# A change to a kernel

A Trainium2 kernel in Tile for eight cores. Each change is traced through the code before it is run; then its result is given, and at the end why.

## The inputs

From the reference program:

~~~python
D_MODEL = 1024
BATCH = 1
SEQ = 1024
DEPTH = 1
CTX_LEN = 256
GRID_W = 64
D_RNN = 1024
N_LRU_BLOCKS = 16
LRU_BLOCK = D_RNN // N_LRU_BLOCKS
CONV_W = 4
LRU_C = 8.0
N_HEADS = 16
HEAD_DIM = 64
D_NA = N_HEADS * HEAD_DIM
WIN_R = 8
WIN_C = 16
QBLK_C = 16
KBLK_C = 32
ROPE_BASE = 10000.0
N_EXPERTS = 16
D_EXPERT = 2048
EC_CAPACITY = 2
IN_SIZES = (D_RNN, D_RNN, D_NA, D_NA, D_NA, D_MODEL, D_MODEL)
N_IN = sum(IN_SIZES)
EPS = 1e-6
NEG_INF = -1e30
kernel_name = 'hybrid_rglru_natten_ecmoe_dit_layer'
_drawn_inputs = setup_float32
def setup_float32(seed: int = 0) -> dict:
    key = jax.random.key(0)
    ks = jax.random.split(key, 24)
    f32 = jnp.float32
    def nrm(k, shape, fan_in):
        return jax.random.normal(k, shape, f32) * (fan_in ** -0.5)
    def small(k, shape):
        return 0.02 * jax.random.normal(k, shape, f32)
    u = jax.random.uniform(ks[14], (DEPTH, 2, D_RNN), f32, minval=0.9, maxval=0.999)
    p = u ** (1.0 / LRU_C)
    lam = jnp.log(p) - jnp.log1p(-p)
    return {
        'x': jax.random.normal(ks[0], (BATCH, SEQ, D_MODEL), f32),
        'c': jax.random.normal(ks[1], (BATCH, D_MODEL), f32),
        'ctx': jax.random.normal(ks[2], (BATCH, CTX_LEN, D_MODEL), f32),
        'c_ctx': jax.random.normal(ks[3], (D_MODEL,), f32),
        'w_mod': nrm(ks[4], (DEPTH, D_MODEL, 6 * D_MODEL), D_MODEL),
        'b_mod': small(ks[5], (DEPTH, 6 * D_MODEL)),
        'w_in': nrm(ks[6], (DEPTH, D_MODEL, N_IN), D_MODEL),
        'b_in': small(ks[7], (DEPTH, N_IN)),
        'conv_w': nrm(ks[8], (DEPTH, CONV_W, D_RNN), CONV_W),
        'conv_b': small(ks[9], (DEPTH, D_RNN)),
        'lru_wa': nrm(ks[10], (DEPTH, 2, N_LRU_BLOCKS, LRU_BLOCK, LRU_BLOCK), LRU_BLOCK),
        'lru_ba': small(ks[11], (DEPTH, 2, D_RNN)),
        'lru_wi': nrm(ks[12], (DEPTH, 2, N_LRU_BLOCKS, LRU_BLOCK, LRU_BLOCK), LRU_BLOCK),
        'lru_bi': small(ks[13], (DEPTH, 2, D_RNN)),
        'lru_lambda': lam,
        'na_rpb': 0.1 * jax.random.normal(ks[15], (DEPTH, N_HEADS, 2 * WIN_R - 1, 2 * WIN_C - 1), f32),
        'w_proj_rnn': nrm(ks[16], (DEPTH, D_RNN, D_MODEL), D_RNN),
        'w_proj_na': nrm(ks[17], (DEPTH, D_NA, D_MODEL), D_NA),
        'w_out': nrm(ks[18], (DEPTH, D_MODEL, D_MODEL), D_MODEL),
        'w_router': nrm(ks[19], (DEPTH, D_MODEL, N_EXPERTS), D_MODEL),
        'w_exp_gate': nrm(ks[20], (DEPTH, N_EXPERTS, D_MODEL, D_EXPERT), D_MODEL),
        'w_exp_up': nrm(ks[21], (DEPTH, N_EXPERTS, D_MODEL, D_EXPERT), D_MODEL),
        'w_exp_down': nrm(ks[22], (DEPTH, N_EXPERTS, D_EXPERT, D_MODEL), D_EXPERT),
        'final_norm': 1.0 + small(ks[23], (D_MODEL,)),
    }
def setup_float32(seed=0):
    import zlib
    import numpy as np
    out = dict(_drawn_inputs(seed))
    spreads = {}
    factors = {'lru_ba': 22.211, 'lru_bi': 8.0, 'na_rpb': 23.407, 'final_norm': 8.725}
    for name, (base, spread) in spreads.items():
        noise = np.random.default_rng([zlib.crc32(name.encode()), seed]).standard_normal(out[name].shape)
        drawn = base * np.exp(spread * noise) if base else spread * noise
        out[name] = __import__('jax').numpy.asarray(drawn.astype(out[name].dtype))
    for name, factor in factors.items():
        out[name] = (out[name] * factor).astype(out[name].dtype)
    return out
def setup_inputs():
    return {k: jnp.asarray(v).astype(jnp.bfloat16) for k, v in setup_float32(0).items()}
~~~

## The kernel

This version passes the check below. Parts that the changes do not touch are left out, as marked.

~~~python
from contextlib import ExitStack
import ml_dtypes
import numpy as np
import concourse.bass as bass
from concourse import mybir
from concourse.kernels.custom_comms.mesh import (
    tile_mesh_allgather_device,
    tile_mesh_alltoall_device,
    tile_mesh_reducescatter_device,
)
F32 = mybir.dt.float32
BF16 = mybir.dt.bfloat16
AF = mybir.ActivationFunctionType
ALU = mybir.AluOpType
AX = mybir.AxisListType
GROUPS = [list(range(8))]
KS = (0, 8, 24, 32)
TY = (0, 1, 1, 2)
ALL3 = ("core_a", "core_b", "hbm")
def input_shard_spec():
    return {
        "conv_w": (None, None, ALL3),
        "conv_b": (None, ALL3),
        "lru_wa": (None, None, ALL3, None, None),
        "lru_ba": (None, None, ALL3),
        "lru_wi": (None, None, ALL3, None, None),
        "lru_bi": (None, None, ALL3),
        "lru_lambda": (None, None, ALL3),
        "na_rpb": (None, ALL3, None, None),
        "w_exp_gate": (None, ALL3, None, None),
        "w_exp_up": (None, ALL3, None, None),
        "w_exp_down": (None, ALL3, None, None),
    }
def _tables():
    bf = ml_dtypes.bfloat16
    ident = np.eye(128, dtype=np.float32)
    rot = np.zeros((128, 128), np.float32)
    for g in range(4):
        for i in range(16):
            rot[g * 32 + 16 + i, g * 32 + i] = -1.0
            rot[g * 32 + i, g * 32 + 16 + i] = 1.0
    tri = (np.arange(128)[:, None] < np.arange(128)[None, :]).astype(np.float32)
    cst = np.concatenate([ident, rot, tri], axis=1).astype(bf)
    t = np.arange(1024)
    inv = 10000.0 ** (-np.arange(16, dtype=np.float64) / 16)
    ang = np.zeros((64, 1024))
# ... lines 47 to 74 left out
def kernel(tc, ins, outs):
    nc = tc.nc
    V, S, G, T, SP = nc.vector, nc.scalar, nc.gpsimd, nc.tensor, nc.sync
# ... lines 78 to 84 left out
    rpb_d = nc.dram_tensor("rpb_pad", [1, 1088], BF16)
    tw_d = nc.dram_tensor("tw_scr", [16, 3 * 38 * 32], BF16)
    xg_d = nc.dram_tensor("xg_scr", [1024, 1024], BF16)
    def mms(out_ap, pairs):
        n = len(pairs)
        for i, (l, r) in enumerate(pairs):
            T.matmul(out_ap, lhsT=l, rhs=r, start=(i == 0), stop=(i == n - 1))
# ... lines 92 to 96 left out
    ):
        def psS(name="psS"):
            return PS.tile([128, 2, 512], F32, name=name, tag="S", bufs=2)
        def psM(shape, dt=F32, name="psM"):
            return PS.tile(shape, dt, name=name, tag="mm", bufs=3)
        def ps1(shape, dt=F32, name="ps1"):
            return PS.tile(shape, dt, name=name, tag="sm", bufs=1)
        def flat(ap):
            return ap.rearrange("p a b -> p (a b)")
        cnt = [0]
        def at(kb, shape, dt=BF16, name="t", bufs=None):
            cnt[0] += 1
            kw = {} if bufs is None else {"bufs": bufs, "tag": name}
            nm = f"{name}_{cnt[0]}" if bufs is None else name
            return M.tile(shape, dt, name=nm, offset=int(kb * 1024), **kw)
        SLOTS = [8 * i for i in range(8)] + [98 + 8 * i for i in range(5)] + [64 + 8 * i for i in range(4)]
        def warm(n):
            pw_ = ps1([128, 384], name="warm")
            for _ in range(n):
                T.matmul(pw_[:], lhsT=ident, rhs=cst[:], start=True, stop=True)
        def slot(i):
            return at(SLOTS[i], [128, 8, 512], name="w")
        cst = K.tile([128, 384], BF16, name="cst")
# ... lines 120 to 122 left out
        prm = K.tile([128, 24], F32, name="prm")
        prm2 = K.tile([128, 6], F32, name="prm2")
        mod1 = K.tile([128, 8, 4], F32, name="mod1")
        mod2 = K.tile([128, 8, 4], F32, name="mod2")
        yrT = K.tile([128, 8, 128], BF16, name="yrT")
        ynT = K.tile([128, 8, 128], BF16, name="ynT")
        sgT = K.tile([128, 8, 256], BF16, name="sgT")
        wrt = K.tile([128, 8, 16], BF16, name="wrt")
        ones = K.tile([128, 128], BF16, name="ones")
        V.memset(ones[:], 1.0)
        if True:
            prmb = K.tile([128, 24], BF16, name="prmb")
            prmm = K.tile([128, 6], BF16, name="prmm")
            ccb = K.tile([128, 8, 2], BF16, name="ccb")
# ... lines 137 to 159 left out
            epst = K.tile([128, 1], F32, name="epst")
            V.memset(epst[:], 1e-6)
            def xload(i):
                src = ins["x"][0, i * 128:(i + 1) * 128, :] if i < 8 else ins["ctx"][0, (i - 8) * 128:(i - 7) * 128, :]
                SP.dma_start(out=xraw[i][:], in_=src)
            for i in range(4):
# ... lines 166 to 184 left out
            def wload(s):
                SP.dma_start(out=win[:, :, s, :], in_=winv[:, :, s, bass.ds(pid * 128, 128)])
            wload(1)
            for g in range(2):
                ps_ = slice(64 * g, 64 * g + 64)
                SP.dma_start(out=lw[ps_, 0:2, 64 * g:64 * g + 64], in_=ins["lru_wa"][0, :, g].rearrange("d i j -> i d j"))
                SP.dma_start(out=lw[ps_, 2:4, 64 * g:64 * g + 64], in_=ins["lru_wi"][0, :, g].rearrange("d i j -> i d j"))
# ... lines 192 to 202 left out
            for half in range(2):
                for ty in range(3):
                    off = 1216 * ty + 32 * (4 if half == 0 else 0)
                    for h in range(2):
                        src = bass.AP(tw_d, off + 480 * h, [[32, 8], [3648, 16], [1, 384]])
# ... lines 208 to 219 left out
            def eload(key, t_):
                e, part, a, b = key
                if part == "d":
                    src = ins["w_exp_down"][0, e].rearrange("(k p) d -> p k d", p=128)[:, 8 * b:8 * b + 8, 512 * a:512 * a + 512]
                else:
                    nm = "w_exp_gate" if part == "g" else "w_exp_up"
                    src = ins[nm][0, e].rearrange("(j p) f -> p j f", p=128)[:, :, 512 * a:512 * a + 512]
                SP.dma_start(out=t_[:], in_=src)
                echunks[key] = t_
# ... lines 229 to 234 left out
            CSLOT = [6, 7] + list(range(8, 17)) + list(range(0, 6)) + [6, 7] + list(range(8, 13))
            def loadc(lo, hi, tok=None):
                for n in range(lo, hi):
                    t_ = slot(CSLOT[n])
                    if tok is not None:
                        G.tensor_copy(out=t_[0:1, 0, 0:1], in_=tok)
                    eload(order[n], t_)
            loadc(0, 2)
            ss = K.tile([128, 10], F32, name="ss")
            rs = K.tile([128, 10], F32, name="rs")
            sd = K.tile([128, 10], F32, name="sd")
            def stat(i):
                junk = at(118 + 2 * (i % 2), [128, 1024], name=f"junk{i % 2}", bufs=1)
                if i % 2 == 0 or i == 9:
                    S.activation(out=junk[:], in_=xraw[i][:], func=AF.Square, accum_out=ss[:, i:i + 1])
                else:
                    V.tensor_tensor_reduce(
                        out=junk[:], in0=xraw[i][:], in1=xraw[i][:], scale=1.0, scalar=0.0,
                        op0=ALU.mult, op1=ALU.add, accum_out=ss[:, i:i + 1],
                    )
            xhs = {}
            def scl(g):
                i = 2 * g
                S.activation(out=sd[:, i:i + 2], in_=ss[:, i:i + 2], func=AF.Sqrt, scale=1.0 / 1024, bias=epst[:])
                V.reciprocal(out=rs[:, i:i + 2], in_=sd[:, i:i + 2])
                for q_, eng in ((0, V), (1, V)):
                    xh = at(167, [128, 1024], name="xh", bufs=4)
                    eng.tensor_scalar(out=xh[:], in0=xraw[i + q_][:], scalar1=rs[:, i + q_:i + q_ + 1], scalar2=None, op0=ALU.mult)
                    xhs[i + q_] = xh
            def turn(g):
                for i in (2 * g, 2 * g + 1):
                    pt = psM([128, 8, 128], BF16, name="pt")
                    for j in range(8):
                        T.transpose(pt[:, j, :], xhs[i][:, j * 128:(j + 1) * 128], ident)
                    dst = xT[:, :, i * 128:(i + 1) * 128] if i < 8 else cT[:, :, (i - 8) * 128:(i - 7) * 128]
                    if i % 2 == 0:
                        V.tensor_copy(out=dst, in_=pt[:])
                    else:
                        S.copy(out=dst, in_=pt[:])
            cth = K.tile([128, 16], F32, name="cth")
            ccf = ccb[:].rearrange("p j v -> p (j v)")
            S.activation(out=cth[:], in_=ccf, func=AF.Tanh, scale=0.5)
            sqd = K.tile([128, 1], F32, name="sqd")
            S.activation(out=sqd[:], in_=epst[:], func=AF.Sqrt)
            V.scalar_tensor_tensor(out=cth[:], in0=cth[:], scalar=1.0, in1=ccf, op0=ALU.add, op1=ALU.mult)
            cs = K.tile([128, 8, 2], BF16, name="cs")
            V.tensor_scalar(out=cs[:].rearrange("p j v -> p (j v)"), in0=cth[:], scalar1=0.5, scalar2=None, op0=ALU.mult)
            V.tensor_copy(out=prm2[:], in_=prmm[:])
            for t in range(7):
# ... lines 284 to 290 left out
                if t == 4:
                    mine1 = K.tile([128, 4], F32, name="mine1")
                    pm = ps1([128, 4], name="pm")
                    for s in range(2):
                        mms(pm[:, 2 * s:2 * s + 2], [(wm[:, j, s, :], cs[:, j, :]) for j in range(8)])
                    for s in range(2):
                        S.activation(out=mine1[:, 2 * s:2 * s + 2], in_=pm[:, 2 * s:2 * s + 2], func=AF.Identity, bias=prm2[:, s:s + 1])
                    tile_mesh_allgather_device(tc, mod1[:], mine1[:], "R p f -> S p R f", replica_groups=GROUPS)
            V.tensor_scalar(out=mod1[:, :, 2:4], in0=mod1[:, :, 2:4], scalar1=1.0, scalar2=None, op0=ALU.add)
            for j in range(8):
                if j in (1, 5):
                    G.tensor_scalar(out=xT[:, j, :], in0=xT[:, j, :], scalar1=mod1[:, j, 2:3], scalar2=mod1[:, j, 0:1], op0=ALU.mult, op1=ALU.add)
                elif j == 3:
                    S.activation(out=xT[:, j, :], in_=xT[:, j, :], func=AF.Identity, scale=mod1[:, j, 2:3], bias=mod1[:, j, 0:1])
                else:
                    V.tensor_scalar(out=xT[:, j, :], in0=xT[:, j, :], scalar1=mod1[:, j, 2:3], scalar2=mod1[:, j, 0:1], op0=ALU.mult, op1=ALU.add)
            for j in range(8):
                if j % 2 == 0:
                    S.activation(out=cT[:, j, :], in_=cT[:, j, :], func=AF.Identity, scale=mod1[:, j, 3:4], bias=mod1[:, j, 1:2])
                else:
                    V.tensor_scalar(out=cT[:, j, :], in0=cT[:, j, :], scalar1=mod1[:, j, 3:4], scalar2=mod1[:, j, 1:2], op0=ALU.mult, op1=ALU.add)
            V.tensor_copy(out=prm[:, 0:18], in_=prmb[:, 0:18])
            def zmm(ps_ap, s, src, c0, n):
                mms(ps_ap, [(win[:, j, s, :], src[:, j, c0:c0 + n]) for j in range(8)])
            hb = K.tile([128, 4], F32, name="hb")
            sp4 = K.tile([128, 2], F32, name="sp4")
            nsp4 = K.tile([128, 2], F32, name="nsp4")
            bq = K.tile([128, 1], F32, name="bq")
# ... lines 319 to 336 left out
            kTr = kT[:].rearrange("p (r c) -> p r c", c=64)
            sg = at(187, [128, 8, 256], name="sg")
            hbg = K.tile([128, 2], F32, name="hbg")
            V.tensor_scalar(out=hbg[:], in0=prm[:, 5:7], scalar1=0.5, scalar2=None, op0=ALU.mult)
            yrnn = at(193, [128, 8, 128], name="yrnn")
            gts = {}
            def zev(s, src, c0, n, dst, scale=None, bias_=None, act=False):
                p = psM([128, n], name="pz")
                zmm(p[:], s, src, c0, n)
                if s == 1 or act:
                    kw = {} if scale is None else {"scale": scale}
                    S.activation(out=dst, in_=p[:], func=AF.Identity, bias=prm[:, s:s + 1] if bias_ is None else bias_, **kw)
                elif scale is None:
                    V.tensor_scalar(out=dst, in0=p[:], scalar1=prm[:, s:s + 1], scalar2=None, op0=ALU.add)
                else:
                    V.tensor_scalar(out=dst, in0=p[:], scalar1=prm[:, s:s + 1], scalar2=scale, op0=ALU.add, op1=ALU.mult)
            def qk_a(which, c):
                nat = at(167, [128, 512], name="nat", bufs=2)
                if which == 0:
                    zev(2, xT, 512 * c, 512, nat[:], 0.125, bq[:], act=True)
                else:
                    zev(3, xT, 512 * c, 512, nat[:])
                return nat
            def qk_b(which, c, nat):
                m1 = at(169, [128, 512], name="m1", bufs=2)
                m2 = at(171, [128, 512], name="m2", bufs=2)
                cs_ = slice(512 * c, 512 * c + 512)
                p2 = psM([128, 512], name="prot")
                T.matmul(p2[:], lhsT=rotm, rhs=nat[:], start=True, stop=True)
                V.tensor_tensor(out=m1[:], in0=nat[:], in1=trig[:, cs_], op=ALU.mult)
                V.tensor_tensor(out=m2[:], in0=p2[:], in1=trig[:, 1024 + 512 * c:1536 + 512 * c], op=ALU.mult)
                if which == 0:
                    for h in range(2):
                        hp = slice(64 * h, 64 * h + 64)
                        V.tensor_tensor(
                            out=qz[h][hp, c, :, ::-1, ::-1], in0=m1[hp].rearrange("p (r j c) -> p j r c", j=4, c=16),
                            in1=m2[hp].rearrange("p (r j c) -> p j r c", j=4, c=16), op=ALU.add,
                        )
                else:
                    V.tensor_tensor(out=kT[:, cs_], in0=m1[:], in1=m2[:], op=ALU.add)
            def conv(src, s0, d0, n):
                p = psM([128, n], name="pconv")
                mms(p[:], [(dg[:, k, :], src[:, s0 + k:s0 + k + n]) for k in range(4)])
                V.tensor_scalar(out=xc[:, d0:d0 + n], in0=p[:], scalar1=prm[:, 11:12], scalar2=None, op0=ALU.add)
            def lgate(gi, d):
                g_ = at((110, 105)[gi], [128, 1280], F32 if gi == 0 else BF16, name=f"gt{gi}", bufs=2)
                p = psS("pgate")
                p2 = psM([128, 256], name="pgate2")
                for c in range(2):
                    T.matmul(p[:, c, :], lhsT=lw[:, gi * 2 + d, :], rhs=xc[:, 256 * d + 512 * c:256 * d + 512 * c + 512], start=True, stop=True)
                T.matmul(p2[:], lhsT=lw[:, gi * 2 + d, :], rhs=xc[:, 256 * d + 1024:256 * d + 1280], start=True, stop=True)
                S.activation(out=g_[:, 0:1024], in_=flat(p[:]), func=AF.Tanh, scale=0.5, bias=hb[:, gi * 2 + d:gi * 2 + d + 1])
                S.activation(out=g_[:, 1024:1280], in_=p2[:], func=AF.Tanh, scale=0.5, bias=hb[:, gi * 2 + d:gi * 2 + d + 1])
                gts[d, gi] = g_
            def coef(d):
                a_ = at(120, [128, 1280], F32, name="a_", bufs=2)
                th = at(130, [128, 1280], name="th", bufs=2)
                S.activation(out=a_[:], in_=gts[d, 0][:], func=AF.Exp, scale=nsp4[:, d:d + 1], bias=nsp4[:, d:d + 1])
                S.activation(out=th[:], in_=gts[d, 0][:], func=AF.Tanh, scale=sp4[:, d:d + 1], bias=sp4[:, d:d + 1])
                G.tensor_tensor(out=gts[d, 0][:], in0=a_[:], in1=a_[:], op=ALU.mult)
                gts[d, 2], gts[d, 3] = a_, th
            def igate(d):
                V.scalar_tensor_tensor(out=gts[d, 1][:], in0=gts[d, 1][:], scalar=1.0, in1=xc[:, 256 * d:256 * d + 1280], op0=ALU.add, op1=ALU.mult)
# ... lines 400 to 402 left out
            mine2 = K.tile([128, 4], F32, name="mine2")
            pm2 = ps1([128, 4], name="pm2")
            for q_, s in enumerate((2, 3, 4, 5)):
                mms(pm2[:, q_:q_ + 1], [(wm[:, j, s, :], cs[:, j, 0:1]) for j in range(8)])
            V.tensor_tensor(out=mine2[:], in0=pm2[:], in1=prm2[:, 2:6], op=ALU.add)
            V.tensor_scalar(out=mine2[:, 2:3], in0=mine2[:, 2:3], scalar1=1.0, scalar2=None, op0=ALU.add)
            tile_mesh_allgather_device(tc, mod2[:], mine2[:], "R p f -> S p R f", replica_groups=GROUPS)
            V.tensor_scalar(out=nsp4[:], in0=sp4[:], scalar1=-4.0, scalar2=None, op0=ALU.mult)
            V.tensor_scalar(out=sp4[:], in0=sp4[:], scalar1=4.0, scalar2=None, op0=ALU.mult)
# ... lines 412 to 416 left out
            def maskadd(half):
                for ty in range(3):
                    (G if half == 0 else V).tensor_tensor(
                        out=bias[:, half, ty * 2:ty * 2 + 2, :], in0=bias[:, half, ty * 2:ty * 2 + 2, :],
                        in1=maskt[:, half, ty:ty + 1, :].broadcast_to([128, 2, 384]), op=ALU.add,
                    )
# ... lines 423 to 434 left out
            coef(1)
            V.scalar_tensor_tensor(out=gts[0, 3][:], in0=gts[0, 0][:], scalar=1.0, in1=gts[0, 3][:], op0=ALU.add, op1=ALU.mult)
            natq0 = qk_a(0, 0)
            igate(1)
            natq1 = qk_a(0, 1)
            qk_b(0, 0, natq0)
            V.scalar_tensor_tensor(out=gts[1, 3][:], in0=gts[1, 0][:], scalar=1.0, in1=gts[1, 3][:], op0=ALU.add, op1=ALU.mult)
            S.activation(out=gts[0, 3][:], in_=gts[0, 3][:], func=AF.Sqrt, scale=0.25, bias=0.0)
            zev(4, xT, 0, 512, vT[:, 0:512], act=True)
            zev(4, xT, 512, 512, vT[:, 512:1024], act=True)
            qk_b(0, 1, natq1)
            S.activation(out=gts[1, 3][:], in_=gts[1, 3][:], func=AF.Sqrt, scale=0.25, bias=0.0)
            zev(4, cT, 0, 256, vcT[:])
            V.tensor_tensor(out=gts[0, 3][:], in0=gts[0, 3][:], in1=gts[0, 1][:], op=ALU.mult)
            vTr = vT[:].rearrange("p (r c) -> p r c", c=64)
            vw = at(176, [128, 4, 512], name="vw")
            for rh in range(2):
                for j in range(4):
                    G.tensor_copy(
                        out=vw[:, j, 256 * rh:256 * rh + 256].rearrange("p (r c) -> p r c", c=32),
                        in_=vTr[:, 8 * rh:8 * rh + 8, KS[j]:KS[j] + 32],
                    )
            ygl = at(136, [128, 1024], name="ygl")
            p = psS("pyg")
            for c in range(2):
                zmm(p[:, c, :], 0, xT, 512 * c, 512)
            S.activation(out=ygl[:], in_=flat(p[:]), func=AF.Gelu_apprx_tanh, bias=prm[:, 0:1])
            def scan(d):
                a_, th, o = gts[d, 2], gts[d, 3], gts[d, 0]
                if d == 0:
                    V.tensor_tensor_scan(out=o[:], data0=a_[:], data1=th[:], initial=0.0, op0=ALU.mult, op1=ALU.add)
                else:
                    V.tensor_tensor_scan(out=o[:, ::-1], data0=a_[:, ::-1], data1=th[:, ::-1], initial=0.0, op0=ALU.mult, op1=ALU.add)
            scan(0)
            V.tensor_tensor(out=gts[1, 3][:], in0=gts[1, 3][:], in1=gts[1, 1][:], op=ALU.mult)
            vb = at(153, [128, 4, 4, 128], name="vb")
            vcb = at(157, [128, 2, 128], name="vcb")
            pt = psM([128, 2, 128], BF16, name="ptc")
            for b in range(2):
                T.transpose(pt[:, b, :], vcT[:, 128 * b:128 * b + 128], ident)
            S.copy(out=vcb[:], in_=pt[:])
            for rb in range(4):
                pt = psM([128, 4, 128], BF16, name="ptv")
                for j in range(4):
                    T.transpose(pt[:, j, :], vw[:, j, 128 * rb:128 * rb + 128], ident)
                if rb % 2 == 0:
                    S.copy(out=vb[:, rb], in_=pt[:])
                else:
                    V.tensor_copy(out=vb[:, rb], in_=pt[:])
            gq = []
            for gi in range(2):
                for c in range(2):
                    gq += [(gi, c, j) for j in range(8)]
            gst = {}
            def gate_step(n):
                for _ in range(n):
                    if not gq:
                        return
                    gi, c, j = gq.pop(0)
                    if j == 0:
                        gst["p"] = psM([128, 512], name="pgz")
                    p = gst["p"]
                    T.matmul(p[:], lhsT=win[:, j, 5 + gi, :], rhs=xT[:, j, 512 * c:512 * c + 512], start=(j == 0), stop=(j == 7))
                    if j == 7:
                        tg = at(166, [128, 512], name="tg", bufs=1)
                        S.activation(out=tg[:], in_=p[:], func=AF.Tanh, scale=0.5, bias=hbg[:, gi:gi + 1])
                        G.tensor_scalar(
                            out=sg[:, 4 * c:4 * c + 4, 128 * gi:128 * gi + 128], in0=tg[:].rearrange("p (a b) -> p a b", b=128),
                            scalar1=0.5, scalar2=0.5, op0=ALU.mult, op1=ALU.add,
                        )
            def yrnn_out():
                hs = gts[0, 2]
                G.tensor_tensor(out=hs[:, 0:1024], in0=gts[0, 0][:, 256:1280], in1=gts[1, 0][:, 0:1024], op=ALU.add)
                G.tensor_tensor(out=flat(yrnn[:]), in0=hs[:, 0:1024], in1=ygl[:], op=ALU.mult)
                tile_mesh_alltoall_device(tc, yrT[:], yrnn[:], replica_groups=GROUPS)
            st = {}
            def stA(it):
                half, j, h = it // 8, (it // 2) % 4, it % 2
                qv = qz[h][:, half, j].rearrange("p r c -> p (r c)")
                kv = kTr[:, 4 * half:4 * half + 12, KS[j]:KS[j] + 32]
                bt = bias[:, half, TY[j] * 2 + h, :]
                sc = psS("sc")
                T.matmul(sc[:, 0, 0:320], lhsT=qv, rhs=kv[:, 0:10, :], start=True, stop=False)
                T.matmul(sc[:, 1, 64:320], lhsT=qv, rhs=kcT[:], start=True, stop=True)
                T.matmul(sc[:, 1, 0:64], lhsT=qv, rhs=kv[:, 10:12, :], start=True, stop=False)
                T.matmul(sc[:, 0, 0:320], lhsT=ident, rhs=bt[:, 0:320], start=False, stop=True)
                T.matmul(sc[:, 1, 0:64], lhsT=ident, rhs=bt[:, 320:384], start=False, stop=True)
                nm = K.tile([128, 1], F32, name="nm", tag="nm", bufs=4)
                V.tensor_reduce(out=nm[:], in_=sc[:, :, 0:320], axis=AX.XY, op=ALU.max, negate=True)
                st[it] = [sc, nm, None]
            def stE(it):
                sc, nm, _ = st[it]
                P = at(158, [128, 640], name="P", bufs=3)
                sm = K.tile([128, 1], F32, name="sm", tag="sm", bufs=4)
                S.activation(out=P[:].rearrange("p (a b) -> p a b", a=2), in_=sc[:, :, 0:320], func=AF.Exp, bias=nm[:], accum_out=sm[:])
                st[it] = [P, sm, None]
            def stB(it):
                P, sm, _ = st[it]
                pt = psM([128, 640], BF16, name="ptp")
                for b in range(5):
                    T.transpose(pt[:, 128 * b:128 * b + 128], P[:, 128 * b:128 * b + 128], ident)
                PT = at(161.75, [128, 640], name="PT", bufs=3)
                if it % 4 == 0 or (it >= 9 and it % 2 == 0):
                    V.tensor_copy(out=PT[:], in_=pt[:])
                else:
                    S.copy(out=PT[:], in_=pt[:])
                st[it][2] = PT
            def stC(it):
                half, j, h = it // 8, (it // 2) % 4, it % 2
                _, sm, PT = st[it]
                ri = K.tile([128, 1], F32, name="ri", tag="ri", bufs=4)
                V.reciprocal(out=ri[:], in_=sm[:])
                if h == 0:
                    st["osb", it // 2] = at((157.5, 176)[it // 2 % 2], [128, 128], name=f"osb{it // 2 % 2}", bufs=2)
                    st["po"] = ps1([128, 2, 64], name="po")
                osb, po = st["osb", it // 2], st["po"]
                pr = []
                for b in range(5):
                    vv = vb[:, half + b, j, 64 * h:64 * h + 64] if b < 3 else vcb[:, b - 3, 64 * h:64 * h + 64]
                    pr.append((PT[:, 128 * b:128 * b + 128], vv))
                mms(po[:, h], pr)
                V.tensor_scalar(out=osb[:, 64 * h:64 * h + 64], in0=po[:, h], scalar1=ri[:], scalar2=None, op0=ALU.mult)
            def stD(it):
                half, j = it // 8, (it // 2) % 4
                if True:
                    pt = psM([128, 128], BF16, name="pto")
                    T.transpose(pt[:], st["osb", it // 2][:], ident)
                    V.tensor_copy(out=ynr[:, 8 * half:8 * half + 8, 16 * j:16 * j + 16], in_=pt[:].rearrange("p (r c) -> p r c", c=16)[:, ::-1, ::-1])
            g1b = at(167, [128, 1024], name="g1b")
            g2b = at(169, [128, 1024], name="g2b")
            mod2b = K.tile([128, 8, 4], BF16, name="mod2b")
            wrs = K.tile([128, 8, 16], BF16, name="wrs")
            brt = K.tile([128, 16], F32, name="brt")
            def gbc(dst, s, hh):
                if s == 0 and hh == 0:
                    V.tensor_copy(out=mod2b[:], in_=mod2[:])
                pb = psM([128, 512], name="pb")
                for r in range(4):
                    T.matmul(pb[:, 128 * r:128 * r + 128], lhsT=mod2b[:, 4 * hh + r, s:s + 1].broadcast_to([128, 128]), rhs=ident, start=True, stop=True)
                S.copy(out=dst[:, 512 * hh:512 * hh + 512], in_=pb[:])
            def router_prep():
                for j in range(8):
                    V.tensor_scalar(out=wrs[:, j, :], in0=wrt[:, j, :], scalar1=mod2[:, j, 2:3], scalar2=None, op0=ALU.mult)
                pbr = psM([128, 16], name="pbr")
                mms(pbr[:], [(mod2b[:, j, 1:2].broadcast_to([128, 128]), wrt[:, j, :]) for j in range(8)])
                V.tensor_copy(out=brt[:], in_=pbr[:])
            pas = []
            def proj_rnn(mh):
                pa = psM([128, 512], name="pa")
                for m in range(4):
                    mms(pa[:, 128 * m:128 * m + 128], [(wt["w_proj_rnn", mh][:, k, 128 * m:128 * m + 128], yrT[:, k, :]) for k in range(8)])
                pas.append(pa)
            def proj_rnn_out(mh):
                ta = at(171 + 2 * mh, [128, 512], F32, name="ta")
                V.tensor_tensor(out=ta[:].rearrange("p (a b) -> p a b", b=128), in0=pas[mh][:].rearrange("p (a b) -> p a b", b=128), in1=sgT[:, 4 * mh:4 * mh + 4, 0:128], op=ALU.mult)
                pas[mh] = ta
            extra = {
                3: lambda: scan(1),
                6: lambda: (yrnn_out(), gbc(g1b, 0, 0)), 7: lambda: (loadc(2, 7), gbc(g1b, 0, 1)),
                8: lambda: gbc(g2b, 3, 0), 9: lambda: gbc(g2b, 3, 1), 10: router_prep,
                11: lambda: tile_mesh_alltoall_device(tc, sgT[:], sg[:], replica_groups=GROUPS),
                15: lambda: proj_rnn(0),
                19: lambda: proj_rnn_out(0),
            }
            gsteps = [2, 2, 8, 2, 2, 8, 2, 3, 3]
            for it in range(24):
                if 4 <= it <= 19:
                    stC(it - 4)
                if 1 <= it <= 16:
                    stE(it - 1)
                if 2 <= it <= 17:
                    stB(it - 2)
                if it < 16:
                    stA(it)
                if it < len(gsteps):
                    gate_step(gsteps[it])
                if it >= 7 and it % 2 == 1 and it - 7 < 16:
                    stD(it - 7)
                if it in extra:
                    extra[it]()
            proj_rnn(1)
            proj_rnn_out(1)
            tile_mesh_alltoall_device(tc, ynT[:], yna[:], replica_groups=GROUPS)
        if True:
            xown = at(138, [128, 1024], BF16, name="xown")
            fnb = at(140, [128, 1024], BF16, name="fnb")
            identf = at(142, [128, 1153], F32, name="identf")
            iota_t = identf[:, 128:1152]
            iota_p = identf[:, 1152:1153]
            SP.dma_start(out=xown[:], in_=ins["x"][0, bass.ds(pid * 128, 128), :])
            SP.dma_start(out=identf[:], in_=identf_d[:])
            loadc(7, 11, ynT[0:1, 0, 0:1])
            mixT = at(147, [128, 8, 128], name="mixT")
            for mh in range(2):
                pn = psM([128, 512], name="pn")
                for m in range(4):
                    mms(pn[:, 128 * m:128 * m + 128], [(wt["w_proj_na", mh][:, k, 128 * m:128 * m + 128], ynT[:, k, :]) for k in range(8)])
                tn = at(175, [128, 512], F32, name="f5", bufs=2)
                V.tensor_tensor(out=tn[:].rearrange("p (a b) -> p a b", b=128), in0=pn[:].rearrange("p (a b) -> p a b", b=128), in1=sgT[:, 4 * mh:4 * mh + 4, 128:256], op=ALU.mult)
                V.tensor_tensor(out=flat(mixT[:, 4 * mh:4 * mh + 4, :]), in0=pas[mh][:], in1=tn[:], op=ALU.add)
            x1 = at(155, [128, 1024], F32, name="x1")
            sq = K.tile([128, 4], F32, name="sq")
            pw = K.tile([128, 1], F32, name="pw")
            V.memset(pw[:], -0.5)
            def half_sq(src, hh, col):
                junk = at(195, [128, 512], name="junk2")
                S.activation(out=junk[:], in_=src[:, 512 * hh:512 * hh + 512], func=AF.Square, accum_out=sq[:, col + hh:col + hh + 1])
            def rms_scale(col, nm):
                V.tensor_tensor(out=sq[:, col:col + 1], in0=sq[:, col:col + 1], in1=sq[:, col + 1:col + 2], op=ALU.add)
                V.tensor_scalar(out=sq[:, col:col + 1], in0=sq[:, col:col + 1], scalar1=1.0 / 1024, scalar2=1e-6, op0=ALU.mult, op1=ALU.add)
                r_ = K.tile([128, 1], F32, name=nm + "rs")
                G.tensor_tensor(out=r_[:], in0=sq[:, col:col + 1], in1=pw[:], op=ALU.pow)
                return r_
# ... lines 648 to 650 left out
            for hh in range(2):
                hs_ = slice(512 * hh, 512 * hh + 512)
                po = psM([128, 512], name="pout")
                mms(po[:], [(mixT[:, k, :], wt["w_out", hh][:, k, :]) for k in range(8)])
                V.tensor_tensor(out=x1[:, hs_], in0=po[:], in1=g1b[:, hs_], op=ALU.mult)
                V.tensor_tensor(out=xb[:, hs_], in0=x1[:, hs_], in1=xown[:, hs_], op=ALU.add)
                half_sq(xb, hh, 0)
            for hh in range(2):
                pt = psM([128, 4, 128], BF16, name="ptx")
                for j in range(4):
                    T.transpose(pt[:, j, :], xb[:, 512 * hh + 128 * j:512 * hh + 128 * j + 128], ident)
                S.copy(out=xhT[:, 4 * hh:4 * hh + 4, :], in_=pt[:])
            r2 = rms_scale(0, "n2")
            pl = ps1([128, 16], name="pl")
            mms(pl[:], [(xhT[:, j, :], wrs[:, j, :]) for j in range(8)])
            warm(20)
            lg = K.tile([128, 16], F32, name="lg")
            V.scalar_tensor_tensor(out=lg[:], in0=pl[:], scalar=r2[:], in1=brt[:], op0=ALU.mult, op1=ALU.add)
            lm = K.tile([128, 1], F32, name="lm")
            V.tensor_reduce(out=lm[:], in_=lg[:], axis=AX.X, op=ALU.max, negate=True)
            ex = K.tile([128, 16], F32, name="ex")
            es = K.tile([128, 1], F32, name="es")
            S.activation(out=ex[:], in_=lg[:], func=AF.Exp, bias=lm[:], accum_out=es[:])
            er = K.tile([128, 1], F32, name="er")
            V.reciprocal(out=er[:], in_=es[:])
            aff = K.tile([128, 8, 2], F32, name="aff")
            V.tensor_scalar(out=flat(aff[:]), in0=ex[:], scalar1=er[:], scalar2=None, op0=ALU.mult)
            af = K.tile([128, 8, 2], F32, name="af")
            V.tensor_scalar(out=xh[:], in0=xb[:], scalar1=r2[:], scalar2=None, op0=ALU.mult)
            tile_mesh_alltoall_device(tc, af[:], aff[:], replica_groups=GROUPS)
            tile_mesh_allgather_device(tc, xg_d[:].rearrange("(r p) f -> r p f", p=128), xh[:], "R p f -> S R p f", replica_groups=GROUPS)
            V.tensor_tensor(out=x1[:], in0=x1[:], in1=xown[:], op=ALU.add)
            loadc(11, 13, af[0:1, 0, 0:1])
            SP.dma_start(out=fnb[:], in_=ins["final_norm"][:].partition_broadcast(128))
            xeT = [[at(159 + 2 * e + hf, [128, 4, 128], name=f"xeT{e}{hf}") for hf in range(2)] for e in range(2)]
            GT = at(163, [128, 2, 1024], name="GT")
            idxf = K.tile([128, 2], F32, name="idxf")
            idxu = [K.tile([128, 1], mybir.dt.uint32, name=f"idxu{e}") for e in range(2)]
# ... lines 689 to 693 left out
            def bcast(e):
                ab = at((181, 151)[e], [128, 1024], F32, name="abc")
                for hh in range(2):
                    pb = psM([128, 512], name="pabc")
                    for r in range(4):
                        T.matmul(pb[:, 128 * r:128 * r + 128], lhsT=af[:, 4 * hh + r, e:e + 1].broadcast_to([128, 128]), rhs=identf[:, 0:128], start=True, stop=True)
                    S.copy(out=ab[:, 512 * hh:512 * hh + 512], in_=pb[:])
                abt[e] = ab
            def diag_eq(e, Qa):
                for i in range(8):
                    G.tensor_scalar(out=Qa[:, i, :], in0=abt[e][:, 128 * i:128 * i + 128], scalar1=af[:, i, e:e + 1], scalar2=None, op0=ALU.is_equal)
                G.tensor_tensor(out=Qa[:], in0=Qa[:], in1=tri3.broadcast_to([128, 8, 128]), op=ALU.mult)
            tri3 = cst[:, 256:384].rearrange("p (o c) -> p o c", o=1)
            def rank_first():
                ab = abt[0]
                C = {}
                for i in (7, 6):
                    C[i] = at((189, 191)[i - 6], [128, 1024], name=f"C{i}")
                    s_ = slice(0, 128 * (i + 1))
                    S.activation(out=C[i][:, s_], in_=ab[:, s_], func=AF.Sign, scale=-1.0, bias=af[:, i, 0:1])
                    S.activation(out=C[i][:, s_], in_=C[i][:, s_], func=AF.Relu)
                Qa = at(193, [128, 8, 128], name="Qa0")
                diag_eq(0, Qa)
                def cv(i):
                    if i == 6:
                        V.tensor_scalar(out=C[i][:, 896:], in0=ab[:, 896:], scalar1=af[:, i, 0:1], scalar2=None, op0=ALU.is_le)
                        return
                    C[i] = at(185, [128, 1024], name="C", bufs=2)
                    V.tensor_scalar(out=C[i][:, 128 * (i + 1):], in0=ab[:, 128 * (i + 1):], scalar1=af[:, i, 0:1], scalar2=None, op0=ALU.is_le)
                    V.tensor_scalar(out=C[i][:, 0:128 * (i + 1)], in0=ab[:, 0:128 * (i + 1)], scalar1=af[:, i, 0:1], scalar2=None, op0=ALU.is_lt)
                rk = psS("rank")
                rkt[0] = rk
                def cm(i):
                    for hh in range(2):
                        T.matmul(rk[:, hh, :], lhsT=ones[:], rhs=C[i][:, 512 * hh:512 * hh + 512], start=(i == 0), stop=(i == 5))
                def qm(i):
                    T.matmul(flat(rk[:])[:, 128 * i:128 * i + 128], lhsT=ones[:], rhs=Qa[:, i, :], start=False, stop=False)
# ... lines 731 to 742 left out
            def rank_second_v(i):
# ... lines 744 to 750 left out
                if i == 0:
                    V.tensor_scalar(out=acc[:, 128:], in0=ab[:, 128:], scalar1=a_i, scalar2=None, op0=ALU.is_le)
                    V.tensor_scalar(out=acc[:, 0:128], in0=ab[:, 0:128], scalar1=a_i, scalar2=None, op0=ALU.is_lt)
                else:
                    if i < 7:
                        s_ = slice(128 * (i + 1), 1024)
                        V.scalar_tensor_tensor(out=acc[:, s_], in0=ab[:, s_], scalar=a_i, in1=acc[:, s_], op0=ALU.is_le, op1=ALU.add)
                    s_ = slice(0, 128 * (i + 1))
                    V.scalar_tensor_tensor(out=acc[:, s_], in0=ab[:, s_], scalar=a_i, in1=acc[:, s_], op0=ALU.is_lt, op1=ALU.add)
            def rank_second_mm():
                rk = psS("rank")
                rkt[1] = rk
                for hh in range(2):
                    s_ = slice(512 * hh, 512 * hh + 512)
                    T.matmul(rk[:, hh, :], lhsT=ones[:], rhs=cq["a"][:, s_], start=True, stop=False)
                    T.matmul(rk[:, hh, :], lhsT=ones[:], rhs=flat(cq["q"][:])[:, s_], start=False, stop=True)
            def pick(e):
                ab, rk = abt[e], rkt[e]
                dum = at(189, [128, 1024], name="dum")
                V.scalar_tensor_tensor(out=dum[:], in0=flat(rk[:]), scalar=iota_p, in1=iota_t, op0=ALU.is_equal, op1=ALU.mult, accum_out=idxf[:, e:e + 1])
                V.tensor_copy(out=idxu[e][:], in_=idxf[:, e:e + 1])
                xe = at(192, [128, 1024], name="xe")
                G.indirect_dma_start(xe[:], None, xg_d[:], bass.IndirectOffsetOnAxis(ap=idxu[e][:], axis=0))
                return xe
            def gates_of(e):
                V.scalar_tensor_tensor(out=GT[:, e], in0=flat(rkt[e][:]), scalar=iota_p, in1=abt[e][:], op0=ALU.is_equal, op1=ALU.mult)
            def dispatch(e, xe):
                for hf in range(2):
                    pt = psM([128, 4, 128], BF16, name="ptxe")
                    for j in range(4):
                        T.transpose(pt[:, j, :], xe[:, 512 * hf + 128 * j:512 * hf + 128 * j + 128], ident)
                    for j in range(4):
                        jj = 4 * hf + j
                        if hf == 0:
                            V.tensor_scalar(out=xeT[e][hf][:, j, :], in0=pt[:, j, :], scalar1=mod2[:, jj, 2:3], scalar2=mod2[:, jj, 1:2], op0=ALU.mult, op1=ALU.add)
                        else:
                            S.activation(out=xeT[e][hf][:, j, :], in_=pt[:, j, :], func=AF.Identity, scale=mod2[:, jj, 2:3], bias=mod2[:, jj, 1:2])
            def ffn(e, q_, hid, mid=None):
                pg = psM([128, 512], name="pg")
                pu = psM([128, 512], name="pu")
                for (pp, w) in ((pg, echunks[e, "g", q_, 0]), (pu, echunks[e, "u", q_, 0])):
                    for f in range(4):
                        mms(pp[:, 128 * f:128 * f + 128], [(w[:, j, 128 * f:128 * f + 128], xeT[e][j // 4][:, j % 4, :]) for j in range(8)])
                if mid is not None:
                    mid()
                sl = at(175, [128, 512], F32, name="f5", bufs=2)
                S.activation(out=sl[:], in_=pg[:], func=AF.Silu)
                V.tensor_tensor(out=flat(hid[:, 4 * q_:4 * q_ + 4, :]), in0=pu[:], in1=sl[:], op=ALU.mult)
            def down(e, c0, n, hid):
                pd = psM([128, n], name="pd")
                hh, o = c0 // 512, c0 % 512
                mms(pd[:], [(hid[:, k, :], echunks[e, "d", hh, k // 8][:, k % 8, o:o + n]) for k in range(16)])
                V.tensor_tensor(out=ye[:, e, c0:c0 + n], in0=pd[:], in1=g2b[:, c0:c0 + n], op=ALU.mult)
            def combine(dq):
                for i in range(8):
                    pc = psM([128, 256], name="pc")
                    mms(pc[:], [(GT[:, e, 128 * i:128 * i + 128], ye[:, e, 256 * dq:256 * dq + 256]) for e in range(2)])
                    if i % 2 == 0:
                        S.copy(out=mo[dq][:, i, :], in_=pc[:])
                    else:
                        V.tensor_copy(out=mo[dq][:, i, :], in_=pc[:])
                tile_mesh_reducescatter_device(tc, mred[dq][:], mo[dq][:], "R p S n -> S p n", replica_groups=GROUPS)
# ... lines 813 to 842 left out
            sq3 = K.tile([128, 4], F32, name="sq3")
# ... lines 844 to 850 left out
            r3 = K.tile([128, 1], F32, name="r3")
# ... lines 852 to 858 left out
~~~

## The check

Each version is built for the chip and then run in the instruction-level simulator with its race detector on. The run must end, and the outputs must be finite and agree with the reference within bounds. A version can fail by a data race, a semaphore race, a deadlock, NaN or inf, wrong values, a read of memory that it has not written, or a refusal by the build. The simulator fills memory that was never written with NaN and refuses most reads of bytes that still belong to an earlier tile. Tile gives a tile its slot at its first write; tiles of one tag take their slots in the order in which the code first writes them, while other ready work may be reordered; a deadlock over slots is found when the kernel is built.

## Change 1, to the kernel above

~~~diff
--- before.py
+++ after.py
@@ -459,12 +459,14 @@
             for c in range(2):
                 zmm(p[:, c, :], 0, xT, 512 * c, 512)
             S.activation(out=ygl[:], in_=flat(p[:]), func=AF.Gelu_apprx_tanh, bias=prm[:, 0:1])
-            def scan(d):
+            def scan(d, lo=0, hi=1280):
                 a_, th, o = gts[d, 2], gts[d, 3], gts[d, 0]
                 if d == 0:
-                    V.tensor_tensor_scan(out=o[:], data0=a_[:], data1=th[:], initial=0.0, op0=ALU.mult, op1=ALU.add)
-                else:
-                    V.tensor_tensor_scan(out=o[:, ::-1], data0=a_[:, ::-1], data1=th[:, ::-1], initial=0.0, op0=ALU.mult, op1=ALU.add)
+                    sl_, ini = slice(lo, hi), o[:, lo - 1:lo]
+                else:
+                    sl_ = slice(1279 - lo, None if hi == 1280 else 1279 - hi, -1)
+                    ini = o[:, 1280 - lo:1281 - lo] if lo else None
+                V.tensor_tensor_scan(out=o[:, sl_], data0=a_[:, sl_], data1=th[:, sl_], initial=ini if lo else 0.0, op0=ALU.mult, op1=ALU.add)
             scan(0)
             V.tensor_tensor(out=gts[1, 3][:], in0=gts[1, 3][:], in1=gts[1, 1][:], op=ALU.mult)
             vb = at(153, [128, 4, 4, 128], name="vb")
@@ -492,7 +494,7 @@
                         return
                     gi, c, j = gq.pop(0)
                     if j == 0:
-                        gst["p"] = psM([128, 512], name="pgz")
+                        gst["p"] = ps1([128, 512], name="pgz")
                     p = gst["p"]
                     T.matmul(p[:], lhsT=win[:, j, 5 + gi, :], rhs=xT[:, j, 512 * c:512 * c + 512], start=(j == 0), stop=(j == 7))
                     if j == 7:
@@ -534,7 +536,7 @@
                 for b in range(5):
                     T.transpose(pt[:, 128 * b:128 * b + 128], P[:, 128 * b:128 * b + 128], ident)
                 PT = at(161.75, [128, 640], name="PT", bufs=3)
-                if it % 4 == 0 or (it >= 9 and it % 2 == 0):
+                if it % 4 == 0 or (it >= 7 and it % 2 == 0):
                     V.tensor_copy(out=PT[:], in_=pt[:])
                 else:
                     S.copy(out=PT[:], in_=pt[:])
@@ -546,14 +548,14 @@
                 V.reciprocal(out=ri[:], in_=sm[:])
                 if h == 0:
                     st["osb", it // 2] = at((157.5, 176)[it // 2 % 2], [128, 128], name=f"osb{it // 2 % 2}", bufs=2)
-                    st["po"] = ps1([128, 2, 64], name="po")
-                osb, po = st["osb", it // 2], st["po"]
+                osb = st["osb", it // 2]
+                po = psM([128, 64], name="po")
                 pr = []
                 for b in range(5):
                     vv = vb[:, half + b, j, 64 * h:64 * h + 64] if b < 3 else vcb[:, b - 3, 64 * h:64 * h + 64]
                     pr.append((PT[:, 128 * b:128 * b + 128], vv))
-                mms(po[:, h], pr)
-                V.tensor_scalar(out=osb[:, 64 * h:64 * h + 64], in0=po[:, h], scalar1=ri[:], scalar2=None, op0=ALU.mult)
+                mms(po[:], pr)
+                V.tensor_scalar(out=osb[:, 64 * h:64 * h + 64], in0=po[:], scalar1=ri[:], scalar2=None, op0=ALU.mult)
             def stD(it):
                 half, j = it // 8, (it // 2) % 4
                 if True:
@@ -568,7 +570,7 @@
             def gbc(dst, s, hh):
                 if s == 0 and hh == 0:
                     V.tensor_copy(out=mod2b[:], in_=mod2[:])
-                pb = psM([128, 512], name="pb")
+                pb = ps1([128, 512], name="pb")
                 for r in range(4):
                     T.matmul(pb[:, 128 * r:128 * r + 128], lhsT=mod2b[:, 4 * hh + r, s:s + 1].broadcast_to([128, 128]), rhs=ident, start=True, stop=True)
                 S.copy(out=dst[:, 512 * hh:512 * hh + 512], in_=pb[:])
@@ -580,23 +582,26 @@
                 V.tensor_copy(out=brt[:], in_=pbr[:])
             pas = []
             def proj_rnn(mh):
-                pa = psM([128, 512], name="pa")
+                if mh == 0:
+                    pas.append(psS("pa"))
                 for m in range(4):
-                    mms(pa[:, 128 * m:128 * m + 128], [(wt["w_proj_rnn", mh][:, k, 128 * m:128 * m + 128], yrT[:, k, :]) for k in range(8)])
-                pas.append(pa)
-            def proj_rnn_out(mh):
-                ta = at(171 + 2 * mh, [128, 512], F32, name="ta")
-                V.tensor_tensor(out=ta[:].rearrange("p (a b) -> p a b", b=128), in0=pas[mh][:].rearrange("p (a b) -> p a b", b=128), in1=sgT[:, 4 * mh:4 * mh + 4, 0:128], op=ALU.mult)
-                pas[mh] = ta
+                    mms(pas[0][:, mh, 128 * m:128 * m + 128], [(wt["w_proj_rnn", mh][:, k, 128 * m:128 * m + 128], yrT[:, k, :]) for k in range(8)])
+            def proj_rnn_out():
+                pa = pas.pop()
+                for mh in range(2):
+                    ta = at(171 + 2 * mh, [128, 512], F32, name="ta")
+                    V.tensor_tensor(out=ta[:].rearrange("p (a b) -> p a b", b=128), in0=pa[:, mh].rearrange("p (a b) -> p a b", b=128), in1=sgT[:, 4 * mh:4 * mh + 4, 0:128], op=ALU.mult)
+                    pas.append(ta)
             extra = {
-                3: lambda: scan(1),
-                6: lambda: (yrnn_out(), gbc(g1b, 0, 0)), 7: lambda: (loadc(2, 7), gbc(g1b, 0, 1)),
-                8: lambda: gbc(g2b, 3, 0), 9: lambda: gbc(g2b, 3, 1), 10: router_prep,
-                11: lambda: tile_mesh_alltoall_device(tc, sgT[:], sg[:], replica_groups=GROUPS),
-                15: lambda: proj_rnn(0),
-                19: lambda: proj_rnn_out(0),
+                1: lambda: scan(1, 0, 320), 2: lambda: scan(1, 320, 640), 3: lambda: scan(1, 640, 960), 4: lambda: scan(1, 960, 1280),
+                6: yrnn_out, 7: lambda: loadc(2, 7),
+                16: lambda: tile_mesh_alltoall_device(tc, sgT[:], sg[:], replica_groups=GROUPS),
             }
-            gsteps = [2, 2, 8, 2, 2, 8, 2, 3, 3]
+            late = {
+                16: lambda: gbc(g1b, 0, 0), 17: lambda: (gbc(g1b, 0, 1), router_prep()), 18: lambda: proj_rnn(0),
+                19: lambda: gbc(g2b, 3, 0), 20: lambda: (gbc(g2b, 3, 1), proj_rnn(1)),
+            }
+            gsteps = [2] * 16
             for it in range(24):
                 if 4 <= it <= 19:
                     stC(it - 4)
@@ -612,8 +617,9 @@
                     stD(it - 7)
                 if it in extra:
                     extra[it]()
-            proj_rnn(1)
-            proj_rnn_out(1)
+                if it in late:
+                    late[it]()
+            proj_rnn_out()
             tile_mesh_alltoall_device(tc, ynT[:], yna[:], replica_groups=GROUPS)
         if True:
             xown = at(138, [128, 1024], BF16, name="xown")
~~~

### Trace

1. The diff, hunk by hunk.
 - `scan` gains `lo, hi`; it touches `gts[d, 0]`, `gts[d, 2]`, `gts[d, 3]` and passes a column of `o` as `initial`.
 - `pgz` moves from tag "mm" (3 slots) to "sm" (1 slot).
 - The `PT` copy threshold goes from `it >= 9` to `it >= 7`.
 - `po` becomes one `psM([128, 64])` per head instead of a shared `ps1` pair.
 - `pb` in `gbc` moves from "mm" to "sm".
 - `proj_rnn` writes both halves of one `psS` tile; `proj_rnn_out` evacuates both after the loop.
 - `extra`, `late`, `gsteps` reschedule scan pieces, `gbc`, `router_prep`, `proj_rnn` and the `sgT` exchange.

2. Scan columns for d = 1. Piece (0, 320) gives `slice(1279, 959, -1)`, columns 1279 down to 960, `initial` 0.0. Piece (320, 640) gives 959 down to 640 with `ini = o[:, 960:961]`, the last column of the first piece. Piece (640, 960) gives 639 down to 320 with `o[:, 640:641]`. Piece (960, 1280) gives `slice(319, None, -1)`, 319 down to 0, with `o[:, 320:321]`. The four cover 1280 columns once each, and each seed is the neighbour just computed. The recurrence is exact: `o` is F32, so the carried value is not rounded to bf16.

3. Is the seed legal and ordered? It is a `[128, 1]` F32 SBUF operand on the same partitions as the data, in the form of a pointer scalar. The Trainium skill's Vector engine page names a pointer scalar among the inputs of `tensor_tensor_scan`. The same page warns that a `[P,1]` value made by the preceding Vector instruction can be read stale without a semaphore. Here the seed is an operand on a Tile-tracked tile, so the write-to-read dependency is visible and Tile emits the wait. All starts lie at partition 0, so no quadrant mismatch arises.

4. Does an earlier content of `gts[1, 0]` still get read? `gts[1, 3] = (gts[1, 0] + 1) * gts[1, 3]` precedes the loop, and the product with `gts[1, 1]` follows `scan(0)`; both precede piece one at it = 1. `yrnn_out` at it = 6 reads `gts[1, 0][:, 0:1024]`, after the last piece at it = 4. Its data is complete.

5. What does `scan(0)` build? lo = 0, hi = 1280, so `sl_ = slice(0, 1280)` and the scan uses `initial=0.0`. However `ini = o[:, lo - 1:lo]` is evaluated as `o[:, -1:0]`, an empty slice, with no guard such as the d = 1 branch has. The operand is discarded: no instruction sees it. Only a slicing check that rejects a zero-length range would stop the build, and no printed line shows one. This stays as a residual build risk, not a finding.

6. The "sm" tag. `pgz` is [128, 512] F32 = 2048 bytes, one bank; the earlier `warm` tile at 1536 bytes already took a bank. The pool is then S: 2 x 2 banks, mm: 3, sm: 1, total 8, unchanged. With `gsteps = [2] * 16`, one `pgz` lives over four trips: its 0-3, 4-7, 8-11, 12-15. Can another "sm" tile be demanded in between? `po` has left the tag, and the first `pb` is at it = 16, after `gate_step` at it = 15 consumed item 32. Each `pgz` is evacuated by the `tg` activation before the next `j == 0`. The one slot suffices, with no cycle.

7. Accumulation in `pgz`: `start=(j == 0)`, `stop=(j == 7)`, with other matmuls between in other banks. The PSUM page says `first_mm` clears only its own bank and quadrants, so the interleaved groups do not damage the partial sum. `tg` is [128, 512], and the four activations write all of `sg`: gi 0 columns 0-127, gi 1 columns 128-255, c picking rows 0-3 or 4-7.

8. The `sgT` exchange moves from 11 to 16. The last `sg` write is traced at it = 15, so the exchange reads complete data. Readers of `sgT` are `proj_rnn_out` after the loop and the `pn` block. At the old position 11 it would have read a half-filled `sg`; the move agrees with the new `gsteps`.

9. `win` and `xT` are now read until it = 15 rather than 8. Does a tile first written meanwhile share their space? Their addresses are left out. New tiles started in the loop before 15 include `P`, `PT`, `osb`, `tg`, and `loadc(2, 7)` at trip 7 in 98-138 KiB. In the old schedule the gates at it = 8 also came after the first of each of these, including `loadc` at 7, so none of them is likely to need the release of `win` or `xT` to proceed in the printed order any more than before. `g1b` at 167 and `g2b` at 169 start later now, which only relaxes them; `tg` at 166 is 1 KiB and ends at 167.

10. `PT` threshold: the only even trips from 7 to 8 is 8, already caught by `it % 4 == 0`. Nothing changes.

11. `po` on "mm". Trip 4 takes `po`, `ptp`; trip 7 takes `po`, `ptp`, `pto`; trip 19 takes `po` and `pto`. Each is evacuated by one V or S instruction that waits only on its own PE work, so three slots rotate. `po[:]` is [128, 64], matching the `osb` half of 64 columns. Separate banks also remove sharing between heads.

12. `proj_rnn`. At 18 `psS("pa")` needs an S slot: sc of 14 and 15 are last read by `stE(14)` at trip 15 and `stE(15)` at trip 16. It is free. `pas[0][:, mh, ...]` puts mh 0 in bank one and mh 1 in bank two; the four column groups per bank run one after another, so a clear of bits leaves finished data alone. `pas.pop()` empties the list and two `ta` are appended in order, so the later `pas[mh][:]` finds [128, 512] F32. The `rank` tiles take S slots long after.

13. `late` order: `gbc(g1b, 0, 0)` at 16 writes `mod2b`; `router_prep` at 17 and the g2b calls at 19 and 20 read it. All four `gbc` halves run; the first consumer of `g1b` is in the `pout` loop, that of `g2b` in `down`. Four `pb` take the single slot in turn, each freed by `S.copy`, and `pl` follows later.

14. Weighing: no ordering, slot, bank or numeric fault follows from the printed lines. The riskiest new access is the seed `o[:, 960:961]`, closed by the piece boundaries of step 2 and the tracked dependency. What remains is the empty slice of step 5 and unseen placements. The forecast is a pass.

Verdict before the run: it passes the check (chance of passing: 77 in 100).

### Result

The version passed the check.

## Why change 1 passed

A near version was refused by the build:

~~~text
ValueError: I-802: Engine Pool is invalid for TensorScalarPtr instruction. Must be DVE. A tensor_tensor_scan runs only on the Vector engine (DVE), and the compiler refuses the program. Use nc.vector.tensor_tensor_scan
~~~

From that version to this one:

~~~diff
--- before.py
+++ after.py
@@ -17,5 +17,4 @@
 KS = (0, 8, 24, 32)
 TY = (0, 1, 1, 2)
-SCANP = True
 ALL3 = ("core_a", "core_b", "hbm")
 def input_shard_spec():
@@ -461,12 +460,12 @@
                 zmm(p[:, c, :], 0, xT, 512 * c, 512)
             S.activation(out=ygl[:], in_=flat(p[:]), func=AF.Gelu_apprx_tanh, bias=prm[:, 0:1])
-            def scan(d):
+            def scan(d, lo=0, hi=1280):
                 a_, th, o = gts[d, 2], gts[d, 3], gts[d, 0]
-                if d == 1 and SCANP:
-                    G.tensor_tensor_scan(out=o[:, ::-1], data0=a_[:, ::-1], data1=th[:, ::-1], initial=0.0, op0=ALU.mult, op1=ALU.add)
-                elif d == 0:
-                    V.tensor_tensor_scan(out=o[:], data0=a_[:], data1=th[:], initial=0.0, op0=ALU.mult, op1=ALU.add)
-                else:
-                    V.tensor_tensor_scan(out=o[:, ::-1], data0=a_[:, ::-1], data1=th[:, ::-1], initial=0.0, op0=ALU.mult, op1=ALU.add)
+                if d == 0:
+                    sl_, ini = slice(lo, hi), o[:, lo - 1:lo]
+                else:
+                    sl_ = slice(1279 - lo, None if hi == 1280 else 1279 - hi, -1)
+                    ini = o[:, 1280 - lo:1281 - lo] if lo else None
+                V.tensor_tensor_scan(out=o[:, sl_], data0=a_[:, sl_], data1=th[:, sl_], initial=ini if lo else 0.0, op0=ALU.mult, op1=ALU.add)
             scan(0)
             V.tensor_tensor(out=gts[1, 3][:], in0=gts[1, 3][:], in1=gts[1, 1][:], op=ALU.mult)
@@ -595,5 +594,5 @@
                     pas.append(ta)
             extra = {
-                0: lambda: scan(1),
+                1: lambda: scan(1, 0, 320), 2: lambda: scan(1, 320, 640), 3: lambda: scan(1, 640, 960), 4: lambda: scan(1, 960, 1280),
                 6: yrnn_out, 7: lambda: loadc(2, 7),
                 16: lambda: tile_mesh_alltoall_device(tc, sgT[:], sg[:], replica_groups=GROUPS),
~~~

The split scan could most easily break where one piece takes over from the previous one, and on which engine runs it. Each later piece starts from `ini = o[:, 1280 - lo:1281 - lo]`. For lo = 320, 640 and 960 that is column 960, 640 and 320, the last column the previous piece wrote. The pieces cover 1279..960, 959..640, 639..320 and 319..0, so no column is skipped or repeated. `o` is F32, so the carried value is not rounded to bf16. The `[P,1]` seed is a tracked tile access, so Tile orders its read after the write. The Vector engine page says the pipeline drain alone would not.

The last input, `gts[1, 3]`, is finished before the loop. `yrnn_out` reads `gts[1, 0]` at trip 6, after the piece at trip 4.

The near version sent direction 1 through `G.tensor_tensor_scan`, under `SCANP`. The build refused it: "Engine Pool is invalid for TensorScalarPtr instruction. Must be DVE." This rule comes from the message. The single `V.tensor_tensor_scan(...)` now serves both directions, so no scan reaches Pool. The near version began the whole scan at trip 0; this one issues its quarters on Vector at trips 1 to 4.

On a chip. No chip run of this version is shown, and a pass in the simulator leaves that open.

The trace in hindsight. The forecast was right. Steps 2 to 4 decided it: piece boundaries, seed and data order. Step 3 treats the scan only as `V.`, and does not say that Pool is barred.

Step 10 holds: 8 is the only even value of `it` that the new threshold adds, and `it % 4 == 0` already caught it. Three details elsewhere are false, none of which changes the verdict. Step 7 says that the four activations write `sg`; they write `tg`, and `G.tensor_scalar` writes `sg`. Step 8 says that an exchange at trip 11 would have read a half-filled `sg`; with two gate matmuls per trip, 24 of 32 are issued by then, so three of its four parts are traced. Step 11 says that each evacuation waits only on its own PE work; the one of `po` also reads `ri`.

Step 5's doubt, the empty slice `o[:, -1:0]`, is settled: the build accepted it. Step 9 rested on left-out addresses of `win` and `xT`; the pass shows no conflict reported by the simulator.

To carry over. When a scan is split into pieces, check that each seed is the column the previous piece wrote last and that every piece is issued on the Vector engine, because the build refuses `tensor_tensor_scan` on Pool.
